# A change to a kernel

A Trainium2 kernel in raw Bass. Each change is traced through the code before it is run; then its result is given, and at the end why.

## The inputs

From the reference program:

~~~python
D_MODEL = 1024
BATCH = 1
SEQ = 1024
DEPTH = 1
A_HEADS = 4
A_HEAD_DIM = 64
A_WIDTH = A_HEADS * A_HEAD_DIM
A_DECAY_LORA = 64
A_ICL_LORA = 64
A_GATE_LORA = 128
A_LN_EPS = 64e-5
B_HEADS = 4
B_HEAD_DIM = 64
B_WIDTH = B_HEADS * B_HEAD_DIM
B_CONV = 4
B_CHUNK = 128
C_Q_HEADS = 8
C_KV_HEADS = 2
C_HEAD_DIM = 64
C_WIDTH = C_Q_HEADS * C_HEAD_DIM
C_KV_WIDTH = C_KV_HEADS * C_HEAD_DIM
WINDOW = 128
C_BLOCK = 128
N_BRANCH = 3
N_GROUPS = 4
EXPERTS_PER_GROUP = 8
N_EXPERTS = N_GROUPS * EXPERTS_PER_GROUP
TOP_K = 2
D_EXPERT = 512
MOE_BLOCK = 128
EPS = 1e-6
ADA_GATE_INIT = 0.5
A_SIZES = (A_WIDTH, A_WIDTH, A_WIDTH, A_DECAY_LORA, A_ICL_LORA, A_GATE_LORA)
A_SHIFT_WIDTH = sum(A_SIZES)
REST_SIZES = (B_WIDTH, B_WIDTH, B_WIDTH, B_WIDTH, B_HEADS, B_HEADS,
              C_WIDTH, C_KV_WIDTH, C_KV_WIDTH, N_BRANCH * D_MODEL)
N_IN = A_SHIFT_WIDTH + sum(REST_SIZES)
kernel_name = 'hybrid_rwkv7_mlstm_swa_hmoe_block'
~~~

The reference program's inputs, by name, type and shape:

~~~text
x: float32 [1, 1024, 1024]
c: float32 [1, 1024]
w_ada: float32 [1, 1024, 6144]
b_ada: float32 [1, 6144]
norm1_g: float32 [1, 1024]
norm2_g: float32 [1, 1024]
w_in: float32 [1, 1024, 5896]
mu_a: float32 [1, 1024]
w0_a: float32 [1, 256]
w2_a: float32 [1, 64, 256]
a0_a: float32 [1, 256]
a2_a: float32 [1, 64, 256]
g2_a: float32 [1, 128, 256]
kk_a: float32 [1, 256]
ka_a: float32 [1, 256]
rk_a: float32 [1, 4, 64]
lnx_g_a: float32 [1, 256]
lnx_b_a: float32 [1, 256]
conv_w_b: float32 [1, 4, 512]
conv_b_b: float32 [1, 512]
bi_b: float32 [1, 4]
bf_b: float32 [1, 4]
hn_g_b: float32 [1, 4, 64]
qn_g_c: float32 [1, 64]
kn_g_c: float32 [1, 64]
sink_c: float32 [1, 8]
w_br_a: float32 [1, 256, 1024]
w_br_b: float32 [1, 256, 1024]
w_br_c: float32 [1, 512, 1024]
w_out: float32 [1, 1024, 1024]
w_rg: float32 [1, 1024, 4]
b_rg: float32 [1, 4]
w_re: float32 [1, 1024, 32]
b_re: float32 [1, 32]
w_e_in: float32 [1, 32, 1024, 1024]
w_e_out: float32 [1, 32, 512, 1024]
~~~

## The kernel

This version passes the check below. Parts that the changes do not touch are left out, as marked.

~~~python
import concourse.bass as bass
from concourse import mybir
from contextlib import ExitStack
T, D = 1024, 1024
P = 128
NT, KT = T // P, D // P
H, N = 4, 64
CH = 8
NG, NE, TOPK, DE = 4, 32, 2, 512
CAP = 96
NX = (T * TOPK - 1) // CAP
NB = NE + NX
NBP = 56
QT = 32
EPS, A_EPS = 1e-6, 64e-5
KAPPA = 0.6065306597126334
BIG = 1e30
def hybrid_block(nc, I, out, dram):
# ... lines 19 to 25 stand in the diff
        PS = [ctx.enter_context(nc.psum_tensor(f"bank{i}", [P, 512], f32))[:, :] for i in range(8)]
        sems = {}
        def sem(name):
            if name not in sems:
                sems[name] = ctx.enter_context(nc.semaphore(name))
            return sems[name]
        def view(off, *dims):
            n = 1
            for d in dims:
                n *= d
            v = SB[:, off:off + n]
            if len(dims) == 2:
                v = v.rearrange("p (a b) -> p a b", a=dims[0])
            if len(dims) == 3:
                v = v.rearrange("p (a b c) -> p a b c", a=dims[0], b=dims[1])
            return v
# ... lines 42 to 46 left out
        TABLE, COUNTS, EXTRAS, X_TABLE = range(NT + 1, NT + 5)
# ... lines 48 to 64 left out
        KC = view(36864, 9 * P)
        VC = view(38016, 9, 2, 65)
        TMP0 = 39296
        CS = view(TMP0, 2, 9, 129)
        KK = view(TMP0 + 2322, 2, T)
        BA = view(TMP0 + 4370, 2, T)
        TMP1 = TMP0 + 6418
        RAW = [view(TMP1, 1028), view(TMP1 + 1028, 1028)]
        at = [TMP1 + 2056]
        def small(*dims):
# ... lines 75 to 77 left out
            v = view(at[0], *dims)
            at[0] += n
# ... lines 80 to 85 stand in the diff
        blk1 = small(P)
# ... lines 87 to 92 stand in the diff
        wr = small(KT, 36)
        br = small(36)
# ... lines 95 to 103 left out
        vrow = view(TMP0 + 1024, P)
# ... lines 105 to 209 left out
        r_lg = view(TMP0 + 4370, NT, 36)
        r0_ = [TMP0 + 4370 + 288]
        def rtmp(*dims):
            n = 1
            for d in dims:
                n *= d
            v = view(r0_[0], *dims)
            r0_[0] += n
            assert r0_[0] <= TMP1 + 1056
            return v
        r_gmx, r_gsum, r_l1, r_l2, r_te, r_w1, r_w2 = (rtmp(NT) for _ in range(7))
        r_gx, r_gv, r_gm, r_ga = rtmp(NG), rtmp(1), rtmp(NG), rtmp(NT, NG)
        r_v, r_rank = rtmp(NT, TOPK), rtmp(NT, TOPK)
        r_m, r_em, r_t = rtmp(NT, TOPK, NE), rtmp(NE), rtmp(TOPK, NE)
        r_mem, r_pre = rtmp(2, NE), rtmp(NT, NE)
# ... lines 225 to 231 stand in the diff
        def rank_bank(t):
# ... lines 233 to 239 stand in the diff
        WE = [[view(12288 * s + 4096 * j, 4, 1024) for j in range(3)] for s in range(2)]
        WX = [view(32768, 4, 1024), view(24576, 4, 1024), view(28672, 4, 1024)]
# ... lines 242 to 253 stand in the diff
            return nc.tensor.matmul(o, l, r, start=start, stop=stop)
        V, A, G, E = nc.vector, nc.scalar, nc.gpsimd, nc.tensor
        TT, TS, STT = V.tensor_tensor, V.tensor_scalar, V.scalar_tensor_tensor
# ... lines 257 to 261 left out
        w_brc = I["w_br_c"][0].rearrange("(a i q) n -> a q i n", a=2, q=N)
        x_t = I["x"][0].rearrange("(t p) n -> t p n", p=P)
# ... lines 264 to 270 stand in the diff
                ap = ap[0] if ap.shape[0] == 1 else ap.rearrange("a b -> (a b)")
            return ap.rearrange("(k p) -> k p", p=P)
# ... lines 273 to 277 left out
        for k, name in enumerate(("qn_g_c", "kn_g_c")):
# ... lines 279 to 290 left out
        slot_target = []
        for r in range(4):
# ... lines 293 to 299 stand in the diff
            (lnxg, I["lnx_g_a"].to_broadcast([P, 256])), (lnxb, I["lnx_b_a"].to_broadcast([P, 256])),
            (hng, I["hn_g_b"].rearrange("a h n -> a (h n)").to_broadcast([P, 256])),
# ... lines 302 to 304 left out
            (br[:, 0:4], I["b_rg"].to_broadcast([P, 4])), (br[:, 4:36], I["b_re"].to_broadcast([P, 32])),
            (sinkr, I["sink_c"].to_broadcast([P, CH])),
# ... lines 307 to 309 left out
        def _(sp):
# ... lines 311 to 321 left out
            def weights(r):
                if r == 1:
                    sp.wait_ge(sem("ada_sum"), 4)
                if r >= 2:
                    sp.wait_ge(sem("proj"), (8, 18)[r - 2])
# ... lines 327 to 343 left out
            def columns(dst, o, c):
                sp.dma_start(dst, w_in[:, :, ds(o + P * c, P)]).then_inc(sem("fill_w"), 16)
            def fill_columns(f):
                sp.dma_start(FWS[f % 2], w_in[:, :, ds((0, OFF_G)[f // NT] + P * (f % NT), P)]).then_inc(s_fill[f % 2], 16)
            def first_gate(c):
                sp.wait_ge(sem("ga_out"), 2 * c)
                sp.dma_start(ga_d[ds(c - 1, 1)].rearrange("o p n -> (o p) n"), ga_o).then_inc(sem("part_st"), 16)
            sp.wait_ge(sem("proj"), 26)
            fill_columns(0)
            fill_columns(1)
            sp.wait_ge(sem("proj"), 34)
# ... lines 355 to 361 left out
            sp.dma_start(FW, w_in[:, :, ds(OFF_G + 2 * D, P)]).then_inc(sem("small_in"), 16)
            first_gate(NT - 1)
            def weights_c(c, first=False):
                if not first:
                    columns(FW, OFF_G + 2 * D, c)
                for a in range(2):
                    sp.dma_start(FWC[64 * a:64 * a + 64], w_brc[a, :, :, ds(P * c, P)]).then_inc(sem("fill_w"), 16)
            def weights_b(c):
                sp.dma_start(FWB, w_in[:, :, ds(OFF_G + D + P * c, P)]).then_inc(sem("fill_wb"), 16)
                sp.dma_start(FBB, w_brb[:, :, ds(P * c, P)]).then_inc(sem("fill_wb"), 16)
# ... lines 372 to 384 left out
            for i in range(4):
                sp.dma_start(HT[:, 2 * i:2 * i + 2], ga_d[2 * i:2 * i + 2].rearrange("c p n -> p c n")).then_inc(m_in[i][0], 16)
# ... lines 387 to 389 left out
            sp.dma_start(gt1, gates_d[0:1, :].to_broadcast([P, D])).then_inc(sem("gate_in"), 16)
            sp.dma_start(gtb, I["b_ada"][:, 2 * D:3 * D].to_broadcast([P, D])).then_inc(sem("gate_in"), 16)
            for dst, src in ((gt2, gates_d[1:2, :]), (gt2b, I["b_ada"][:, 5 * D:6 * D])):
                sp.dma_start(dst[0:CAP, :], src[:, 0:768].to_broadcast([CAP, 768])).then_inc(sem("gate_in"), 16)
                for t in range(3):
                    sp.dma_start(dst[CAP:P, ts(t, 256)], src[:, 768:D].to_broadcast([QT, 256])).then_inc(sem("gate_in"), 16)
            def w_in_half(e, s, j):
                sp.dma_start(WE[s][j], I["w_e_in"][0, ds(e, 1), 512 * j:512 * j + 512, :]
                             .rearrange("a (p k) n -> p (a k) n", p=P)).then_inc(sem(f"win{s}{j}_in"), 16)
            def w_out_of(e, s):
                sp.dma_start(WE[s][2], I["w_e_out"][0, ds(e, 1)]
                             .rearrange("a (p k) n -> p (a k) n", p=P)).then_inc(sem(f"wout{s}_in"), 16)
# ... lines 402 to 417 left out
            for n, v in enumerate((sh2, sc2)):
                sp.dma_start(mods_d[n].rearrange("(k p) -> p k", p=P), v, allow_slow_non_contiguous=True).then_inc(sem("gate_in"), 16)
# ... lines 420 to 430 left out
            sp.wait_ge(sem("xs0_in"), 16)
# ... lines 432 to 459 left out
            sp.wait_ge(sem("router_dve"), EXTRAS)
            n_extra = sp.value_load(i_ex[0:1, NX:NX + 1], min_val=0, max_val=NX)
            sp.wait_ge(sem("y"), 2 * NE)
            with sp.If(n_extra > 0):
                with sp.Fori(0, NX) as j:
                    with sp.If(n_extra > j):
                        e = sp.value_load(i_ex[0:1, ds(j, 1)], min_val=0, max_val=NE - 1)
                        sp.wait_ge(sem("extra_go"), j + 1)
                        for k in range(2):
                            sp.dma_start(WE[0][k], I["w_e_in"][0, ds(e, 1), 512 * k:512 * k + 512, :]
                                         .rearrange("a (p k) n -> p (a k) n", p=P)).then_inc(sem("extra_w"), 16)
                        sp.dma_start(WE[0][2], I["w_e_out"][0, ds(e, 1)]
                                     .rearrange("a (p k) n -> p (a k) n", p=P)).then_inc(sem("extra_w"), 16)
                    with sp.Else():
# ... lines 474 to 479 stand in the diff
            def link(ins):
                chain[0] += 1
                ins.then_inc(sem("pool_step"), 1)
                pool.wait_ge(sem("pool_step"), chain[0])
# ... lines 484 to 521 left out
            link(G.memset(KC[:, 0:P], 0.0))
# ... lines 523 to 526 left out
            link(G.iota(i_tok, pattern=[[P, NT]], base=0, channel_multiplier=1))
            G.memset(eps24, 1e-24).then_inc(sem("setup_pool"), 1)
            pool.wait_ge(s_slot[0], slot_target[0])
            for i in range(4):
# ... lines 531 to 540 stand in the diff
                    pool.wait_ge(sem("b_num"), c)
                    pool.wait_ge(sem("b_wv"), c)
                G.tensor_copy(b_q, QK[:, 0:2, ts(c, P)])
                G.tensor_copy(b_v[:, :, 0:64], VO[:, ds(c, 1), 0:256].rearrange("p o (h n) -> p (o h) n", h=H))\
# ... lines 545 to 549 left out
            def attn(c, first=False):
                if not first:
                    pool.wait_ge(sem("c_scores"), c)
                G.tensor_copy(c_k, KC[:, ds(P * c, 2 * P)])
                G.tensor_copy(c_q, QC[:, :, ts(c, P)]).then_inc(sem("mix_staged"), 1)
            attn(0, True)
            with pool.Fori(1, NT) as c:
                attn(c)
            for c in range(NT):
                pool.wait_ge(sem("b_exp"), c + 1)
                G.tensor_tensor(b_e, b_e, U.unsqueeze(1).to_broadcast([P, H, P]), ALU.mult).then_inc(sem("b_masked"), 1)
                if c < NT - 1:
                    staged(c + 1)
            def by_tile(v):
# ... lines 564 to 570 stand in the diff
                    pool.wait_ge(sem("a_tr"), c)
                    pool.wait_ge(sem("a_lo"), 12 * c)
                G.tensor_copy(a_v, PA[:, 4:6, ts(c, P)]).then_inc(sem("mix_staged"), 1)
            def tmix(c, first=False):
# ... lines 575 to 581 left out
                for q in range(6):
                    for b in halves:
                        G.tensor_tensor(a_lo[q][b], a_sm[b, :, 0, b], lvl[b, q, b].unsqueeze(1).to_broadcast([N, H, N]),
# ... lines 585 to 615 left out
            for rows in e_xs:
                link(G.memset(rows, 0.0))
            pool.wait_ge(sem("router_dve"), TABLE)
            pool.wait_ge(sem("xn_st0"), 16 * NT // 2)
            pool.wait_ge(sem("xn_st1"), 16 * NT // 2)
            def gather(e, s, wait):
                if wait:
                    G.tensor_copy(i_ix[s], i_tab[:, ds(e, 1)]).then_inc(sem("ix_set"), 1)
                    pool.wait_ge(sem("ix_set"), e - 1)
                    pool.wait_ge(sem("xs_used"), e - 1)
                pool.sem_inc(sem("gather_go"), 1)
                pool.indirect_dma_start(out=e_xs[s][0:CAP], out_offset=None, in_=xn_d,
                                        in_offset=bass.IndirectOffsetOnAxis(ap=(i_ix[s] if wait else i_tab[:, e:e + 1])[0:CAP], axis=0),
                                        bounds_check=T - 1, oob_is_err=False)\
# ... lines 630 to 639 stand in the diff
            with pool.If(n_extra > 0):
                pool.wait_ge(sem("router_dve"), X_TABLE)
# ... lines 642 to 647 stand in the diff
                        pool.indirect_dma_start(out=e_xs[1][0:CAP], out_offset=None, in_=xn_d,
# ... lines 649 to 669 stand in the diff
            pe.wait_ge(sem("vecs_in"), 16 * len(vec_rows))
# ... lines 671 to 728 left out
            def group(width, operands, ready=None):
# ... lines 730 to 737 left out
                ins.then_inc(sem("proj"), 1)
# ... lines 739 to 975 left out
            def tmix(c, first=False):
# ... lines 977 to 1031 left out
                for h in range(H):
                    a, p = h % 2, h // 2
                    rows = slice(64 * a, 64 * a + 64)
                    mm(PS[3][rows, ts(p, P)], a_WU[:, h, 0:N], a_sm[:, h, 1, :])
                    ins = mm(PS[4][rows, ts(p, N)], a_WU[:, h, 0:N], a_tok[:, 0, ts(h, N)])
                for h in range(H):
                    a, p = h % 2, h // 2
                    rows = slice(64 * a, 64 * a + 64)
# ... lines 1040 to 1096 left out
            def ranks(t):
                pe.wait_ge(sem("router_dve"), t + 1)
# ... lines 1099 to 1104 left out
                mm(o, ones, r_pre[:, t], False, True).then_inc(sem("r_rank"), 1)
# ... lines 1106 to 1138 left out
            mm(PS[5][:, 0:NE], ones, r_pre[:, NT - 1], False, True).then_inc(sem("r_rank"), 1)
            table(NT - 1)
            pe.wait_ge(sem("router_dve"), COUNTS)
# ... lines 1142 to 1164 left out
            def step(e, s, w, turn):
                pe.wait_ge(sem(f"win{w}0_in"), 16 * turn + 16)
# ... lines 1167 to 1169 left out
                pe.wait_ge(sem(f"win{w}1_in"), 16 * turn + 16)
                first(s, WE[w], 1).then_inc(sem("win_used"), 1)
            def close(e, w, turn, hT=e_hT):
                pe.wait_ge(sem("e_hT"), e + 1)
                pe.wait_ge(sem(f"wout{w}_in"), 16 * turn + 16)
                pe.wait_ge(sem("y_out"), 2 * e)
                second(WE[w], hT)
            pe.wait_ge(sem("xs0_in"), 16)
# ... lines 1178 to 1196 left out
            pe.wait_ge(sem("y_out"), 4)
# ... lines 1198 to 1205 left out
            pe.wait_ge(sem("router_dve"), EXTRAS)
            n_extra = pe.value_load(i_ex[0:1, NX:NX + 1], min_val=0, max_val=NX)
            with pe.If(n_extra > 0):
# ... lines 1209 to 1213 left out
                pe.wait_ge(sem("router_dve"), X_TABLE)
                with pe.Fori(0, NX) as j:
                    with pe.If(n_extra > j):
# ... lines 1217 to 1225 left out
                        pe.wait_ge(sem("y_out"), 2 * (NE + j))
# ... lines 1227 to 1232 left out
        def _(act):
            chain = [0]
            def link(ins):
                chain[0] += 1
                ins.then_inc(sem("act_step"), 1)
                act.wait_ge(sem("act_step"), chain[0])
# ... lines 1239 to 1250 left out
            A.activation(ss[:, 0:4], ss[:, 0:4], ACT.Sqrt, scale=1.0 / D, bias=EPS).then_inc(sem("x_ss"), 1)
            act.wait_ge(sem("setup_dve"), VECS)
            link(A.activation(cond, cond, ACT.Silu))
            A.activation(condb, cond.unsqueeze(2).to_broadcast([P, 8, 32]), ACT.Copy).then_inc(sem("setup_act"), 1)
# ... lines 1255 to 1257 left out
            A.activation(ss[:, 4:8], ss[:, 4:8], ACT.Sqrt, scale=1.0 / D, bias=EPS).then_inc(sem("x_ss"), 1)
# ... lines 1259 to 1275 left out
            def bank():
                act.wait_ge(sem("proj"), g[0] + 1)
# ... lines 1278 to 1297 left out
            def row(n):
# ... lines 1299 to 1305 left out
                act.dma_start(gates_d[n // 2:n // 2 + 1, ts(n % 2, 512)], rowb[0:1, :]).then_inc(sem("row_out"), 16)
# ... lines 1307 to 1352 left out
            def filled(c, half):
# ... lines 1354 to 1356 left out
                A.activation(RAW[0][:, ds(3 + 512 * half, 512)], (PS[1], PS[7])[half], ACT.Copy).then_inc(sem("pa_out"), 1)
# ... lines 1358 to 1443 left out
            def y_out(c):
                act.wait_ge(sem("mix_yT"), 2 * NT + c + 1)
                A.activation(PA[:, 0:2, ts(c, P)], PS[0][:, 0:256].rearrange("p (a n) -> p a n", a=2), ACT.Copy)\
                    .then_inc(sem("mix_done"), 1)
# ... lines 1448 to 1485 left out
            for t in range(NT):
# ... lines 1487 to 1491 left out
                A.activation(ss[:, t:t + 1], ss[:, t:t + 1], ACT.Sqrt, scale=1.0 / D, bias=EPS).then_inc(sem("o_ss"), 1)
# ... lines 1493 to 1502 left out
            act.wait_ge(sem("router_dve"), TABLE)
            def xT_out(e, s, ks=KT):
                act.wait_ge(sem("xs_used"), e + 1)
                for k in range(ks):
                    ins = A.activation(e_xT[s][:, k, :], PS[k // 4][:, ts(k % 4, CAP)], ACT.Identity,
# ... lines 1508 to 1514 left out
            def silu(e, first=False):
                act.wait_ge(sem("win_used"), e + 1)
                if not first:
                    act.wait_ge(sem("e_act"), e)
# ... lines 1519 to 1571 stand in the diff
            with act.Else():
                act.nop()
            act.sem_inc(sem("extra_end"), 1)
            for t in range(NT):
                act.wait_ge(sem("f_sum"), t + 1)
# ... lines 1577 to 1579 left out
        def _(dve):
            chain = [0]
            dsem = sem("dve_step")
            def link(ins):
                chain[0] += 1
                ins.then_inc(dsem, 1)
                dve.wait_ge(dsem, chain[0])
# ... lines 1587 to 1602 left out
            def norms(n):
                dve.wait_ge(sem("x_ss"), n + 1)
                link(V.reciprocal(rstd[:, 4 * n:4 * n + 4], ss[:, 4 * n:4 * n + 4]))
                for t in range(4 * n, 4 * n + 4):
                    TS(XB[t], XB[t], rstd[:, t:t + 1], None, ALU.mult).then_inc(sem("x_norm"), 1)
# ... lines 1608 to 1635 left out
            for half in range(2):
                for k in K_DVE:
                    h = HT[:, k, ts(half, 512)]
                    TS(h, h, sc1[:, k:k + 1], sh1[:, k:k + 1], ALU.mult, ALU.add).then_inc(sem("xT_v"), 1)
# ... lines 1640 to 1670 left out
            STT(g48(g_ax), gif[:, :, 4:8], -1.0, gif[:, :, 4:8], ALU.mult, ALU.max).then_inc(sem("gates_dve"), 1)
            dve.wait_ge(sem("gates_act"), G_LN)
            STT(g48(g_lf), gif[:, :, 4:8], 0.0, g48(g_t), ALU.min, ALU.subtract).then_inc(sem("gates_dve"), 1)
# ... lines 1674 to 1681 left out
            TS(g_D[0:32, :], ident[0:32, 0:32], g_cm[0:32, 127:128], None, ALU.mult).then_inc(sem("gates_dve"), 1)
# ... lines 1683 to 1695 left out
            TS(g_mr[0:32, :], g_cm[0:32, :], g_mc[0:32, 0:1], None, ALU.max).then_inc(sem("gates_dve"), 1)
# ... lines 1697 to 1703 left out
            def weighted(c):
                dve.wait_ge(sem("mix_staged"), NT + c + 1 if c else 1)
                TT(b_wv, b_v, bc(g_w[:, ts(c, 4)], 65), ALU.mult).then_inc(sem("b_wv"), 1)
# ... lines 1707 to 1721 left out
            def attn_scaled(c):
                for n in range(2):
# ... lines 1724 to 1727 left out
                    TT(c_sc[:, heads, :], c_sc[:, heads, :], bc(c_sum[:, heads], 2 * P), ALU.mult).then_inc(sem("c_scaled"), 1)
            def attn(c):
# ... lines 1730 to 1736 left out
                STT(PA[:, c], PA[:, c], mu[:, c:c + 1], RAW[0][:, 3:3 + T], ALU.mult, ALU.add).then_inc(sem("a_shift"), 1)
# ... lines 1738 to 1744 left out
            def middles(c):
# ... lines 1746 to 1749 left out
                TT(a_sgt, a_sgt, CS[:, :, ds(c + 1, 1), 64].rearrange("p a o -> p (a o)"), ALU.add).then_inc(sem("a_nb"), 1)
# ... lines 1751 to 1761 left out
            def keyed(q):
# ... lines 1763 to 1769 left out
                TS(KK[:, p, hs], PA[:, 2 + p, hs], kkc[:, p:p + 1], None, ALU.mult).then_inc(sem("a_kk"), 1)
# ... lines 1771 to 1779 left out
            def mlstm(c):
# ... lines 1781 to 1804 left out
                for h in range(H):
                    a, p = h % 2, h // 2
                    rows = slice(64 * a, 64 * a + 64)
# ... lines 1808 to 1823 left out
                lk(TT(b_hh, b_h[:, :, 0:64], bc(b_rd, 64), ALU.mult))
                lk(TT(b_sq, b_hh, b_hh, ALU.mult))
                lk(V.tensor_reduce(out=b_ms, in_=b_sq, axis=AX, op=ALU.add))
                TS(b_ms, b_ms, 1.0 / N, EPS, ALU.mult, ALU.add).then_inc(sem("root_asked"), 1)
# ... lines 1828 to 1831 left out
                lk(TT(b_hh, b_hh, bc(b_ms, 64), ALU.mult))
                lk(TT(b_hh, b_hh, hng.rearrange("p (h n) -> p h n", h=H), ALU.mult))
                TT(b_hh, b_hh, VO[:, ds(c, 1), 256:512].rearrange("p o (h n) -> p (o h) n", h=H), ALU.mult).then_inc(sem("mix_y"), 1)
                if 1 <= c <= 4:
                    dve.wait_ge(sem("a_ss"), c)
# ... lines 1837 to 1843 stand in the diff
                dve.wait_ge(sem("fill"), F_A + 8 * c + 2 * n + 2)
# ... lines 1845 to 1851 left out
            def tmix(c, first=False):
# ... lines 1853 to 1856 left out
                idb = id64.unsqueeze(1).to_broadcast([P, H, N])
# ... lines 1858 to 1912 left out
                for h in range(H):
                    a, p = h % 2, h // 2
                    rows = slice(64 * a, 64 * a + 64)
# ... lines 1916 to 1939 left out
            TT(r_lg, wr, bc(sh2, 36), ALU.mult).then_inc(sem("setup_dve"), 1)
            dve.wait_ge(sem("setup_dve"), WR_SHIFT)
            TT(wr, wr, bc(sc2, 36), ALU.mult).then_inc(sem("setup_dve"), 1)
# ... lines 1943 to 1954 left out
            def router(t):
# ... lines 1956 to 1960 left out
                STT(r_lg[:, t, :], PS[6][:, 0:36], rstd[:, t:t + 1], br, ALU.mult, ALU.add).then_inc(sem("r_lg"), 1)
            def route(t):
# ... lines 1963 to 1969 left out
                for a, l in enumerate((r_l1, r_l2)):
                    v = r_v[:, t, a:a + 1]
                    link(V.tensor_reduce(out=l[:, t:t + 1], in_=r_em, axis=AX, op=ALU.max))
                    link(STT(r_t[:, 0], r_em, l[:, t:t + 1], r_io, ALU.is_ge, ALU.mult))
                    link(V.tensor_reduce(out=v, in_=r_t[:, 0], axis=AX, op=ALU.max))
                    link(TS(r_m[:, t, a], r_io, v, None, ALU.is_equal))
                    if a == 0:
                        link(STT(r_em, r_m[:, t, 0], -2 * BIG, r_em, ALU.mult, ALU.add))
                if t >= 2:
                    dve.wait_ge(sem("r_rank"), t - 1)
                TT(r_mem[:, t % 2], r_m[:, t, 0], r_m[:, t, 1], ALU.add).then_inc(sem("router_dve"), 1)
                if t < NT - 1:
                    dve.wait_ge(sem("router_dve"), t + 1)
                    link(TT(r_pre[:, t + 1], r_pre[:, t], r_mem[:, t % 2], ALU.add))
            def place(t):
                dve.wait_ge(sem("r_rank"), t + 1)
                if t >= 2:
# ... lines 1987 to 1999 stand in the diff
                    route(t - 1)
# ... lines 2001 to 2013 left out
                TS(o_n[t % 2].rearrange("p (j k q) -> p j k q", j=2, k=4), o_x[t % 2].rearrange("p (j q k) -> p j k q", j=2, k=4),
# ... lines 2015 to 2017 left out
            router(NT - 1)
# ... lines 2019 to 2025 stand in the diff
            TT(r_te, r_l2, r_l1, ALU.subtract).then_inc(sem("r_arg"), 1)
            dve.wait_ge(sem("r_exp"), 2)
            link(V.tensor_reduce(out=r_gsum, in_=r_ga, axis=AX, op=ALU.add))
            link(TS(r_w2, r_te, 1.0, None, ALU.add))
# ... lines 2030 to 2033 left out
            def blocks_known():
                dve.wait_ge(sem("router_dve"), COUNTS)
                link(TS(r_nx, r_cnt, float(CAP), None, ALU.is_gt))
                for m in range(2, (T - 1) // CAP + 1):
                    link(STT(r_nx, r_cnt, float(CAP * m), r_nx, ALU.is_gt, ALU.add))
                link(V.tensor_tensor_scan(out=r_cum, data0=ones[:, 0:NE], data1=r_nx, initial=0.0, op0=ALU.mult, op1=ALU.add))
                link(TT(r_ov, r_cum, r_nx, ALU.subtract))
                link(TT(r_ov, r_ov, r_io, ALU.add))
                link(TS(r_ov, r_ov, -1.0, None, ALU.add))
                link(TT(x_m, r_m, r_ov.unsqueeze(1).unsqueeze(1).to_broadcast([P, NT, TOPK, NE]), ALU.mult))
                link(V.tensor_reduce(out=r_over, in_=x_m, axis=AX, op=ALU.add))
                link(TS(r_own, r_v, -1.0, float(NE), ALU.mult, ALU.add))
                link(TS(r_div, r_rank, float(CAP), None, ALU.is_ge))
                link(TT(r_over, r_over, r_div, ALU.mult))
                for m in range(2, (T - 1) // CAP + 1):
                    link(STT(r_div, r_rank, float(CAP * m), r_div, ALU.is_ge, ALU.add))
# ... lines 2050 to 2058 stand in the diff
                link(V.tensor_reduce(out=r_exs[:, 0:NX], in_=r_ex, axis=AX, op=ALU.add))
                link(TS(r_exs[:, 0:NX], r_exs[:, 0:NX], float(NE - 1), None, ALU.min))
                link(V.tensor_copy(r_exs[:, NX:NX + 1], r_cum[:, NE - 1:NE]))
                V.tensor_copy(i_ex, r_exs).then_inc(sem("router_dve"), 1)
            def blocks_table():
                TS(r_own, r_own, float(-NE), None, ALU.add).then_inc(sem("x_step"), 1)
                dve.wait_ge(sem("x_step"), 1)
                for a, (hot, into) in enumerate(((x_hot, x_in), (x_hot2, x_in2))):
# ... lines 2067 to 2076 stand in the diff
                    dve.wait_ge(sem("e_hT"), e)
                for r in range(3):
                    ins = TT(e_h[:, r, :], e_g[:, r, :], E_GU[r][:, P:2 * P], ALU.mult)
                ins.then_inc(sem("e_act"), 1)
            def y_out(e, s, wait):
                for u in range(2):
                    dve.wait_ge(sem("y"), 2 * e + u + 1)
# ... lines 2084 to 2090 stand in the diff
                    dve.wait_ge(sem("win_used"), used)
                for t in range(3):
                    rows = e_xs[s][ts(t, QT), :].rearrange("p (k b n) -> p k b n", b=4, n=QT)
                    for b in range(4):
                        ins = V.transpose(e_xT[s][ts(b, QT), :, ts(t, QT)], rows[:, :, b, :])
                ins.then_inc(sem("xs_used"), 1)
            def turn_h(e, again=True, hT=e_hT):
# ... lines 2098 to 2100 left out
                for t in range(3):
                    for q in range(4):
                        r, c = (q, t) if q < 3 else (t, 3)
                        ins = V.transpose(hT[ts(q, QT), :, ts(t, QT)],
                                          e_h[ts(c, QT), r, :].rearrange("p (n k) -> p k n", k=4))
# ... lines 2106 to 2108 left out
            for k in range(4, KT):
                ins = TS(e_xT[0][:, k, :], PS[1][:, ts(k - 4, CAP)], sc2e[:, k:k + 1], sh2e[:, k:k + 1], ALU.mult, ALU.add)
# ... lines 2111 to 2116 left out
            y_out(0, 0, None)
            turn_h(1)
            turn_x(3, 1, 1, 2)
            activate(2)
            y_out(1, 1, None)
# ... lines 2122 to 2138 stand in the diff
                pair(i)
            blocks_known()
# ... lines 2141 to 2152 stand in the diff
                blocks_table()
                with dve.Fori(0, NX) as j:
                    with dve.If(n_extra > j):
# ... lines 2156 to 2158 left out
                        y_out(NE + j, 0, None)
                    with dve.Else():
                        dve.nop()
            with dve.Else():
# ... lines 2163 to 2170 stand in the diff
    import numpy as np
    import concourse.bacc as bacc
# ... lines 2173 to 2177 left out
        arrays[f"in_{name}"] = a
        I[name] = nc.dram_tensor(f"in_{name}", a.shape, mybir.dt.from_np(a.dtype), kind="ExternalInput").ap()
# ... lines 2180 to 2186 stand in the diff
    r = run_bass_kernel_spmd(nc, [arrays], core_ids=[0])
    return r.results[0]["out_0"]
~~~

## The check

Each version is built for the chip and then run in the instruction-level simulator with its race detector on. The run must end, and the outputs must be finite and agree with the reference within bounds. A version can fail by a data race, a semaphore race, a deadlock, NaN or inf, wrong values, a read of memory that it has not written, or a refusal by the build. The simulator fills memory that was never written with NaN and refuses most reads of bytes that still belong to an earlier tile.

## Change 1, to the kernel above

~~~diff
--- before.py
+++ after.py
@@ -19,7 +19,7 @@
     f32, i32 = mybir.dt.float32, mybir.dt.int32
     ALU, ACT, AX = mybir.AluOpType, mybir.ActivationFunctionType, mybir.AxisListType.X
     ds, ts = bass.ds, bass.ts
-    x1_d, xn_d, yslot_d, gates_d, ga_d, mods_d = dram
+    x1_d, xn_d, ytok_d, gates_d, ga_d, mods_d = dram
     ctx = ExitStack()
     with ctx:
         SB = ctx.enter_context(nc.sbuf_tensor("arena", [P, 52992], f32))[:, :]
@@ -80,6 +80,7 @@
             assert at[0] <= 52992, at[0]
             return v
         ident, ones = small(P), small(P)
+        e_y1 = view(at[0], D)
         msk = small(4, P)
         sU, U = msk[:, 0, :], msk[:, 1, :]
         dist = small(2, 2 * P)
@@ -87,6 +88,7 @@
         hd2 = small(2)
         id64 = small(N)
         lvl = small(7, P)
+        e_hTl = view(at[0], 4, CAP)
         lnxg, lnxb, hng = small(256), small(256), small(256)
         w2a2 = small(256)
         g2s = small(256)
@@ -225,7 +227,7 @@
         x_m = view(r0_[0], NT, TOPK, NE)
         r_hot, r_in = rtmp(2, TOPK, P), rtmp(2, TOPK, NE)
         r_cnt, r_nx, r_cum, r_ov, r_io = (rtmp(NE) for _ in range(5))
-        r_i4, r_iP, r_tok = rtmp(NG), rtmp(P), rtmp(NT)
+        r_i4, r_iP, r_tok = rtmp(NG), rtmp(P), rtmp(NT, TOPK)
         r_own, r_over, r_div = (rtmp(NT, TOPK) for _ in range(3))
         r_ex, r_exs = rtmp(NX, NE), rtmp(NX + 1)
         x_hot, x_in = view(29184, NT, P), view(30208, NT, NX)
@@ -233,7 +235,8 @@
             return PS[6][:, 64:64 + NE] if t < NT - 2 else PS[4 * (t - NT + 2)][:, 0:NE]
         x_hot2, x_in2 = view(30720, NT, P), view(31744, NT, NX)
         sb_i = ctx.enter_context(nc.sbuf_tensor("ints", [P, 160], i32))[:, :]
-        i_tok, i_s1, i_s2 = (sb_i[:, 8 * k:8 * k + 8] for k in range(3))
+        i_tok, i_dst, i_dstx = sb_i[:, 0:8], sb_i[:, 8:8 + NE], sb_i[:, 122:122 + NX]
+        i_dx = [sb_i[:, 144 + k:145 + k] for k in range(3)]
         i_tab = sb_i[:, 40:40 + NBP]
         i_ex = sb_i[:, 100:100 + NX + 1]
         i_ix = [sb_i[:, 152:153], sb_i[:, 153:154], sb_i[:, 154:155]]
@@ -242,12 +245,11 @@
         e_xs = [view(TMP0 + 2322 + D * s, D) for s in range(2)]
         e_xT = [view(TMP0 + KT * CAP * s, KT, CAP) for s in range(2)]
         e_h, e_hT, e_g = view(36864, 3, P), view(37248, 4, CAP), view(37632, 3, P)
-        e_hTl = view(38784, 4, CAP)
-        e_y = [view(38016, 768), view(TMP0 + 1536, 768)]
+        e_y = [view(38016, D), e_y1]
         E_GU = [PS[3], PS[4], PS[7]]
         gt2, gt2b = view(TMP1 + 1056, 768), view(38912, 768)
         f_x = [view(12288 + 1024 * t, D) for t in range(NT)]
-        f_y = [[view(2048 * i, D), view(2048 * i + 1024, D)] for i in range(4)]
+        f_y = [view(2048 * t if t < 6 else 20480 + 2048 * (t - 6), TOPK, D) for t in range(NT)]
         def bc(ap, n):
             return ap.unsqueeze(2).to_broadcast([ap.shape[0], ap.shape[1], n])
         def mm(o, l, r, start=True, stop=True):
@@ -264,7 +266,7 @@
         out_t = out[0].rearrange("(t p) n -> t p n", p=P)
         x1_t = x1_d.rearrange("(t p) n -> t p n", p=P)
         xn_t = xn_d.rearrange("(t p) n -> t p n", p=P)
-        ys_b = yslot_d.rearrange("(b p) n -> b p n", p=CAP)
+        y_t = ytok_d.rearrange("(a t p) n -> t p a n", a=TOPK, p=P)
         OFF_QK, OFF_VO, OFF_IF, OFF_QC, OFF_KC, OFF_G = 1024, 1536, 2048, 2056, 2568, 2824
         def as_rows(ap):
             while len(ap.shape) > 1:
@@ -293,7 +295,7 @@
             slot_count[r % 2] += 16 * len(slot_loads(r))
             slot_target.append(slot_count[r % 2])
         s_slot = [sem("weights_slot0"), sem("weights_slot1")]
-        fy_in = [(sem("fy_in0"), 0), (sem("fy_in1"), 0), (sem("xs0_in"), 16 * (NE // 2)), (sem("xs1_in"), 16 * (NE // 2))]
+        fy_in = [(sem("fy_in0"), 0), (sem("fy_in1"), 0), (sem("rows_in2"), 16), (sem("rows_in3"), 16)]
         m_in = [(sem("wide_in0"), 80), (sem("wide_in1"), 80), (s_slot[0], slot_target[2]), (s_slot[1], slot_target[3])]
         smalls = [
             (bif[:, 0:4], I["bi_b"].to_broadcast([P, 4])), (bif[:, 4:8], I["bf_b"].to_broadcast([P, 4])),
@@ -474,6 +476,13 @@
                         sp.nop()
             with sp.Else():
                 sp.nop()
+            sp.wait_ge(sem("extra_end"), 1)
+            for a in range(2):
+                sp.wait_ge(sem(f"y_st{a}"), 16 * NE // 2)
+            for t in range(NT):
+                if t >= 4:
+                    sp.wait_ge(fy_in[t % 4][0], fy_in[t % 4][1] + 16)
+                sp.dma_start(f_y[t], y_t[t]).then_inc(fy_in[t % 4][0], 16)
         @block.gpsimd
         def _(pool):
             chain = [0]
@@ -531,10 +540,6 @@
                 G.tensor_copy(RING[0][:, :, ts(i, P)].rearrange("p k (a n) -> p k a n", a=2),
                               QW.rearrange("p k (a i n) -> p k a i n", a=2, i=4)[:, :, :, i])\
                     .then_inc(sem("setup_pool"), 1)
-            pool.wait_ge(sem("proj"), 8)
-            for b in range(NE, NB):
-                pool.dma_start(ys_b[b].rearrange("p (a n) -> p a n", a=8), KC[0:CAP, 0:P].unsqueeze(1).to_broadcast([CAP, 8, P]))\
-                    .then_inc(sem("slots_zero"), 16)
             pool.wait_ge(sem("c_normed"), 5)
             def staged(c):
                 if c:
@@ -564,7 +569,6 @@
                 return v.rearrange("p (t n) -> p t n", n=P)
             def add_to(dst, v):
                 return G.tensor_tensor(dst, dst, by_tile(v), ALU.add)
-            pool.wait_ge(sem("slots_zero"), 16 * NX)
             pool.wait_ge(sem("b_k"), NT)
             def staged(c):
                 if c:
@@ -630,10 +634,38 @@
                     .then_inc(sem(f"xs{s}_in"), 16)
             gather(0, 0, False)
             gather(1, 1, False)
-            with pool.Fori(1, NE // 2) as i:
-                for s in range(2):
-                    pool.wait_ge(sem(f"xs{s}_in"), 16 * i)
-                    gather(2 * i + s, s, True)
+            def scatter(y, ix, stored):
+                pool.sem_inc(sem("gather_go"), 1)
+                pool.indirect_dma_start(out=ytok_d, out_offset=bass.IndirectOffsetOnAxis(ap=ix[0:CAP], axis=0), in_=y[0:CAP, :],
+                                        in_offset=None, bounds_check=TOPK * T - 1, oob_is_err=False).then_inc(stored, 16)
+            def scatter_of(e, s, stored):
+                if stored is not None:
+                    pool.wait_ge(sem(f"y_st{s}"), stored)
+                G.tensor_copy(i_dx[s], i_dst[:, ds(e, 1)]).then_inc(sem("dx_set"), 1)
+                pool.wait_ge(sem("dx_set"), e + 1)
+                pool.wait_ge(sem("y_out"), 2 * e + 2)
+                scatter(e_y[s], i_dx[s], sem(f"y_st{s}"))
+            def next_gather(e, s, turn):
+                pool.wait_ge(sem(f"xs{s}_in"), 16 * turn)
+                gather(e, s, True)
+            next_gather(2, 0, 1)
+            next_gather(3, 1, 1)
+            pool.wait_ge(sem("router_dve"), COUNTS)
+            next_gather(4, 0, 2)
+            scatter_of(0, 0, None)
+            next_gather(5, 1, 2)
+            scatter_of(1, 1, None)
+            next_gather(6, 0, 3)
+            with pool.Fori(1, NE // 2 - 3) as i:
+                e = 2 * i
+                scatter_of(e, 0, 16 * i)
+                next_gather(e + 5, 1, i + 2)
+                scatter_of(e + 1, 1, 16 * i)
+                next_gather(e + 6, 0, i + 3)
+            scatter_of(NE - 6, 0, 16 * (NE // 2 - 3))
+            next_gather(NE - 1, 1, NE // 2 - 1)
+            for e in range(NE - 5, NE):
+                scatter_of(e, e % 2, 16 * (e // 2))
             pool.wait_ge(sem("router_dve"), EXTRAS)
             n_extra = pool.value_load(i_ex[0:1, NX:NX + 1], min_val=0, max_val=NX)
             pool.wait_ge(sem("xs_used"), NE)
@@ -642,6 +674,7 @@
                 with pool.Fori(0, NX) as j:
                     with pool.If(n_extra > j):
                         pool.wait_ge(sem("extra_go"), j + 1)
+                        G.tensor_copy(i_dx[2], i_dstx[:, ds(j, 1)])
                         G.tensor_copy(i_ix[2], i_tab[:, ds(NE + j, 1)]).then_inc(sem("ix_set"), 1)
                         pool.wait_ge(sem("ix_set"), NE - 1 + j)
                         pool.sem_inc(sem("gather_go"), 1)
@@ -649,21 +682,13 @@
                                                 in_offset=bass.IndirectOffsetOnAxis(ap=i_ix[2][0:CAP], axis=0),
                                                 bounds_check=T - 1, oob_is_err=False)\
                             .then_inc(sem("extra_xs"), 16)
+                        pool.wait_ge(sem("y_out"), 2 * (NE + j) + 2)
+                        scatter(e_y[0], i_dx[2], sem("y_stx"))
+                        pool.wait_ge(sem("y_stx"), 16 * j + 16)
                     with pool.Else():
                         pool.nop()
             with pool.Else():
                 pool.nop()
-            pool.wait_ge(sem("slots_zero"), 16 * NX)
-            pool.wait_ge(sem("extra_end"), 1)
-            for s in range(2):
-                pool.wait_ge(sem(f"y_st{s}"), 32 * NE // 2)
-            for t in range(NT):
-                if t >= 4:
-                    pool.wait_ge(sem("f_sum"), t - 3)
-                for k, ix in enumerate((i_s1, i_s2)):
-                    pool.indirect_dma_start(out=f_y[t % 4][k], out_offset=None, in_=yslot_d,
-                                            in_offset=bass.IndirectOffsetOnAxis(ap=ix[:, t:t + 1], axis=0))\
-                        .then_inc(fy_in[t % 4][0], 16)
         @block.tensor
         def _(pe):
             pe.wait_ge(sem("setup_pool"), IDENT)
@@ -1519,53 +1544,36 @@
                 for r in range(3):
                     ins = A.activation(e_g[:, r, :], E_GU[r][:, 0:P], ACT.Silu)
                 ins.then_inc(sem("e_silu"), 1)
-            def store_rows(b, y, stored):
-                rows = ys_b[ds(b, 1)].rearrange("o p n -> (o p) n")
-                act.dma_start(rows[0:CAP, 0:768], y[0:CAP, :]).then_inc(stored, 16)
-                act.dma_start(rows[0:CAP, 768:D].rearrange("(t p) n -> p t n", p=QT),
-                              y[CAP:P, :].rearrange("p (t n) -> p t n", t=3)).then_inc(stored, 16)
-            def store(e, s):
-                act.wait_ge(sem("y_out"), 2 * e + 2)
-                store_rows(e, e_y[s], sem(f"y_st{s}"))
             act.wait_ge(sem("gate_in"), 160 + 64)
             xT_out(0, 0, 4)
             modulate(1, 1)
             silu(0, True)
             silu(1)
             modulate(2, 0)
-            store(0, 0)
             silu(2)
             modulate(3, 1)
-            store(1, 1)
             silu(3)
             modulate(4, 0)
-            store(2, 0)
             with act.Fori(2, NE // 2) as i:
                 e = 2 * i
                 silu(e)
                 modulate(e + 1, 1)
-                store(e - 1, 1)
                 silu(e + 1)
                 with act.If(i < NE // 2 - 1):
                     modulate(e + 2, 0)
                 with act.Else():
                     act.nop()
-                store(e, 0)
             act.wait_ge(sem("router_dve"), EXTRAS)
             n_extra = act.value_load(i_ex[0:1, NX:NX + 1], min_val=0, max_val=NX)
-            act.wait_ge(sem("slots_zero"), 16 * NX)
-            store(NE - 1, 1)
             with act.If(n_extra > 0):
                 for s in range(2):
-                    act.wait_ge(sem(f"y_st{s}"), 32 * NE // 2)
+                    act.wait_ge(sem(f"y_st{s}"), 16 * NE // 2)
                 act.sem_inc(sem("extra_go"), 1)
                 with act.Fori(0, NX) as j:
                     with act.If(n_extra > j):
                         xT_out(NE + j, 1)
                         silu(NE + j)
-                        act.wait_ge(sem("y_out"), 2 * (NE + j) + 2)
-                        store_rows(NE + j, e_y[0], sem("y_stx"))
-                        act.wait_ge(sem("y_stx"), 32 * j + 32)
+                        act.wait_ge(sem("y_stx"), 16 * j + 16)
                         act.sem_inc(sem("extra_go"), 1)
                     with act.Else():
                         act.nop()
@@ -1837,7 +1845,6 @@
                     TS(k_rn[c - 1], PS[4], 1e-24, None, ALU.max).then_inc(sem("a_kkn"), 1)
             for c in range(NT):
                 mlstm(c)
-            dve.wait_ge(sem("slots_zero"), 16 * NX)
             dve.wait_ge(sem("a_prep"), 1)
             chain0 = chain[0]
             def gated(c, n, first=False):
@@ -1987,13 +1994,14 @@
                     dve.wait_ge(sem("r_tab"), t - 1)
                 rank = rank_bank(t).unsqueeze(1).to_broadcast([P, TOPK, NE])
                 link(TT(r_t, r_m[:, t], rank, ALU.mult))
-                TS(r_in[:, t % 2], r_m[:, t], r_tok[:, t:t + 1], None, ALU.mult)
+                TT(r_in[:, t % 2], r_m[:, t], bc(r_tok[:, t], NE), ALU.mult)
                 link(V.tensor_reduce(out=r_rank[:, t], in_=r_t, axis=AX, op=ALU.add))
                 TT(r_hot[:, t % 2], r_iP.unsqueeze(1).to_broadcast([P, TOPK, P]), bc(r_rank[:, t], P), ALU.is_equal)\
                     .then_inc(sem("r_hot"), 1)
             V.memset(r_pre[:, 0], 0.0)
             dve.wait_ge(sem("setup_pool"), R_IOTAP)
-            link(TS(r_tok, i_tok, float(-T), None, ALU.add))
+            TS(r_tok[:, :, 0], i_tok, float(-2 * T), None, ALU.add)
+            link(TS(r_tok[:, :, 1], i_tok, float(-T), None, ALU.add))
             for t in range(NT):
                 if t:
                     router(t - 1)
@@ -2019,7 +2027,9 @@
             route(NT - 1)
             place(NT - 1)
             dve.wait_ge(sem("r_tab"), NT)
-            TS(i_tab[:, 0:NE], PS[7][:, 0:NE], float(T), None, ALU.add).then_inc(sem("router_dve"), 1)
+            link(TS(r_cum, PS[7][:, 0:NE], float(-T), float(T), ALU.is_lt, ALU.mult))
+            STT(i_tab[:, 0:NE], PS[7][:, 0:NE], float(T), r_cum, ALU.add, ALU.add).then_inc(sem("router_dve"), 1)
+            TS(i_dst, PS[7][:, 0:NE], float(2 * T), None, ALU.add)
             dve.wait_ge(sem("r_rank"), NT + 1)
             V.tensor_copy(r_cnt, PS[5][:, 0:NE]).then_inc(sem("router_dve"), 1)
             TT(r_ga, r_lg[:, :, 0:NG], bc(r_gmx, NG), ALU.subtract).then_inc(sem("r_arg"), 1)
@@ -2050,9 +2060,6 @@
                 link(TT(r_own, r_own, r_over, ALU.add))
                 link(TT(r_own, r_own, r_div, ALU.add))
                 link(STT(r_rank, r_div, -float(CAP), r_rank, ALU.mult, ALU.add))
-                link(STT(r_div, r_own, float(CAP), r_rank, ALU.mult, ALU.add))
-                for a, isl in enumerate((i_s1, i_s2)):
-                    V.tensor_copy(isl, r_div[:, :, a])
                 for j in range(NX):
                     ins = TS(r_ex[:, j, :], r_cum, float(j), None, ALU.is_le)
                 link(ins)
@@ -2067,10 +2074,12 @@
                     TT(hot, r_iP.unsqueeze(1).to_broadcast([P, NT, P]), bc(r_rank[:, :, a], P), ALU.is_equal)
                     TT(into, r_iP[:, 0:NX].unsqueeze(1).to_broadcast([P, NT, NX]), bc(r_own[:, :, a], NX), ALU.is_equal)                        .then_inc(sem("x_step"), 1)
                     dve.wait_ge(sem("x_step"), a + 2)
-                    ins = TT(into, into, bc(r_tok, NX), ALU.mult)
+                    ins = TT(into, into, bc(r_tok[:, :, a], NX), ALU.mult)
                 ins.then_inc(sem("r_hot"), 1)
                 dve.wait_ge(sem("r_tab"), NT + 1)
-                TS(i_tab[:, NE:NBP], PS[7][:, 0:NBP - NE], float(T), None, ALU.add).then_inc(sem("router_dve"), 1)
+                link(TS(r_cum[:, 0:NX], PS[7][:, 0:NX], float(-T), float(T), ALU.is_lt, ALU.mult))
+                TS(i_dstx, PS[7][:, 0:NX], float(2 * T), None, ALU.add)
+                STT(i_tab[:, NE:NB], PS[7][:, 0:NX], float(T), r_cum[:, 0:NX], ALU.add, ALU.add).then_inc(sem("router_dve"), 1)
             def activate(e, turned=True):
                 dve.wait_ge(sem("e_silu"), e + 1)
                 if turned:
@@ -2084,7 +2093,9 @@
                     if u == 0 and wait is not None:
                         dve.wait_ge(sem(f"y_st{s}"), wait)
                     cols = slice(512 * u, 512 * u + (512, 256)[u])
-                    TT(e_y[s][:, cols], PS[5 + u][:, 0:(512, 256)[u]], gt2[:, cols], ALU.mult).then_inc(sem("y_out"), 1)
+                    for r in ((0, 1), (2,))[u]:
+                        TT(e_y[s][ts(r, QT), 768:D], PS[5 + u][CAP:P, ts(r % 2, 256)], gt2[CAP:P, ts(r, 256)], ALU.mult)
+                    TT(e_y[s][0:CAP, cols], PS[5 + u][0:CAP, 0:(512, 256)[u]], gt2[0:CAP, cols], ALU.mult).then_inc(sem("y_out"), 1)
             def turn_x(e, s, turn, used):
                 dve.wait_ge(sem(f"xs{s}_in"), 16 * turn + 16)
                 if used is not None:
@@ -2122,17 +2133,17 @@
             turn_h(2)
             turn_x(4, 0, 2, 3)
             activate(3)
-            y_out(2, 0, 32)
+            y_out(2, 0, 16)
             turn_h(3)
             turn_x(5, 1, 2, 4)
             def pair(i):
                 e = 2 * i
                 activate(e)
-                y_out(e - 1, 1, 32 * (i - 1))
+                y_out(e - 1, 1, 16 * (i - 1))
                 turn_h(e)
                 turn_x(e + 2, 0, i + 1, e + 1)
                 activate(e + 1)
-                y_out(e, 0, 32 * i)
+                y_out(e, 0, 16 * i)
                 turn_h(e + 1)
                 turn_x(e + 3, 1, i + 1, e + 2)
             with dve.Fori(2, NE // 4) as i:
@@ -2141,12 +2152,12 @@
             with dve.Fori(NE // 4, NE // 2 - 1) as i:
                 pair(i)
             activate(NE - 2)
-            y_out(NE - 3, 1, 32 * (NE // 2 - 2))
+            y_out(NE - 3, 1, 16 * (NE // 2 - 2))
             turn_h(NE - 2)
             activate(NE - 1)
             turn_h(NE - 1, False, e_hTl)
-            y_out(NE - 2, 0, 32 * (NE // 2 - 1))
-            y_out(NE - 1, 1, 32 * (NE // 2 - 1))
+            y_out(NE - 2, 0, 16 * (NE // 2 - 1))
+            y_out(NE - 1, 1, 16 * (NE // 2 - 1))
             dve.wait_ge(sem("router_dve"), EXTRAS)
             n_extra = dve.value_load(i_ex[0:1, NX:NX + 1], min_val=0, max_val=NX)
             with dve.If(n_extra > 0):
@@ -2163,8 +2174,8 @@
                 dve.nop()
             dve.wait_ge(sem("gate_in"), 160 + 64 + 16 * NT)
             for t in range(NT):
-                y0, y1 = f_y[t % 4]
-                dve.wait_ge(fy_in[t % 4][0], fy_in[t % 4][1] + 32 * (t // 4) + 32)
+                y0, y1 = f_y[t][:, 0], f_y[t][:, 1]
+                dve.wait_ge(fy_in[t % 4][0], fy_in[t % 4][1] + 16 * (t // 4) + 16)
                 link(STT(f_x[t], y0, w1[:, t:t + 1], f_x[t], ALU.mult, ALU.add))
                 STT(f_x[t], y1, w2[:, t:t + 1], f_x[t], ALU.mult, ALU.add).then_inc(sem("f_sum"), 1)
 def kernel(**inputs):
@@ -2180,7 +2191,7 @@
     f32, i32 = mybir.dt.float32, mybir.dt.int32
     out = nc.dram_tensor("out_0", (1, T, D), f32, kind="ExternalOutput").ap()
     dram = [nc.dram_tensor(n, s, d, kind="Internal").ap() for n, s, d in (
-        ("x1", (T, D), f32), ("xnorm", (T, D), f32), ("y_slots", (NB * CAP, D), f32),
+        ("x1", (T, D), f32), ("xnorm", (T, D), f32), ("y_rows", (TOPK * T, D), f32),
         ("gate_rows", (2, D), f32),
         ("first_gate", (KT, P, T), f32), ("mods", (2, D), f32))]
     hybrid_block(nc, I, out, dram)
~~~

### Trace

1. The hunks in order:
- `yslot_d` becomes `ytok_d`, declared (2048, 1024).
- `e_y1` lies over `msk` and `dist`; `e_hTl` lies over `lnxg` and part of `lnxb`.
- `r_tok` becomes [NT, TOPK].
- Integer columns `i_dst`, `i_dstx` and `i_dx` replace `i_s1` and `i_s2`.
- `e_y` widens to 1024; `f_y` becomes eight buffers; `y_t` replaces `ys_b`; `fy_in` names `rows_in2` and `rows_in3` with base 16.
- SP loads the final rows.
- Pool loses zeroing and the `slots_zero` waits, gains scatters interleaved with gathers, and loses the final gathers.
- Act loses its stores.
- DVE changes its `slots_zero` wait, table decoding, `y_out`, the `y_st` counts and the final waits.

2. Integer space. NX = 2047//96 = 21 and NB = 53. Columns are `i_tok` 0:8, `i_dst` 8:40, `i_tab` 40:96, `i_ex` 100:122, `i_dstx` 122:143, `i_dx` 144:147 and `i_ix` 152:155. None meet.

3. Temporary space. `rtmp` may use 7474-4658 = 2816 columns. The sum is 56+41+32+608+320+640+160+(4+128+16)+48+672+22 = 2747. This is 69 columns, or 276 bytes, below the limit. `x_m` has 512 columns and lies exactly over `r_hot`, leaving `r_tok` alone.

4. Are the decoded indices right? First choices enter as tok-2048, second choices as tok-1024, empty slots as 0. The scatter index adds 2048: tok, 1024+tok, and 2048, which `bounds_check=TOPK * T - 1` drops. The gather index adds 1024 and another 1024 when v < -1024: first choice tok, second choice tok, empty 1024, dropped. Edges: first choice of token 1023 is -1025, below -1024; second choice of token 0 is -1024, not below. The fp32 values are exact, and `bc(r_tok[:, t], NE)` has shape [P, 2, 32].

5. Who orders the reads of PS[7]? DVE reads it for `r_cum`, `i_tab` and `i_dst`, and only afterwards increments to COUNTS with the `r_cnt` copy. PE has `pe.wait_ge(sem("router_dve"), COUNTS)` before the hidden expert lines, and Pool waits COUNTS before scatter 0. `i_dst` is therefore covered although it follows the TABLE increment. For extras, `i_dstx` precedes the X_TABLE increment that Pool awaits. `NE:NB` is 21 wide, matching `0:NX`. `r_cum` is linked before its reader, and its last older use, the copy into `r_exs`, is past.

6. Is the new `y_out` legal and complete? The 128 PSUM rows hold rows 0..95 for columns 0..767 and, in rows 96..127, three groups of 32 tokens for columns 768..1023. For u=0 groups 0 and 1 come from PS[5] columns 0 and 256; for u=1 group 2 comes from PS[6] column 0. Targets are partitions 0, 32 and 64, columns 768:1024. Gate slices use partitions 96:128, where SP loads the 768:D gate three times. One input is PSUM and one SBUF, both starting in quadrant 3; by the Trainium skill's VectorE page, a changed output quadrant only holds an instruction, and a hang needs two SBUF inputs in different quadrants. The counted instruction is last in each half. All [96, 1024] bytes are written.

7. Aliases. `e_y[0]` covers 38016:39040 and meets `gt2b` at 38912. `gt2b` is the bias for `gt2`, which `y_out` reads finished, and `e_xT[0]` at 39296 already overlies its tail. The sum itself is in hidden lines. `msk` and `dist` total 512+512 = 1024, exactly `e_y1`; `blk1` begins behind it. The rank matmuls precede `r_tab` NT, awaited by DVE before the experts, and the mixers that use the masks precede routing. `e_hTl` takes 384 columns of `lnxg`/`lnxb`, norm constants of the finished mixer. No printed expert line reads these.

8. Scatter counts. Scatters 0 and 1 need no earlier store. Trip i=1: scatter 2 waits `y_st0` 16, gather 7 waits `xs1_in` 48 after gathers 1, 3, 5; scatter 3 waits 16; gather 8 waits 64 after 0, 2, 4, 6. Middle trip i=6: scatter 12 waits 96, gather 17 waits 128, gather 18 waits 144. Last trip i=12: scatters 24 and 25, gathers 29 and 30. The tail has scatter 26 at 208, gather 31 at 240, then scatters 27..31, the last at 240. `dx_set` is e+1 each time. Only one scatter per `y_st` semaphore is in flight, so its sixteen increments cannot be mixed with another's.

9. Can Pool and DVE block each other? `y_out(2, 0, 16)` needs scatter 0, which follows gather 4 only; gather 4 needs `xs_used` 3. `turn_x(5)` needs gather 5, whose `xs_used` 4 comes from `turn_x(3)`. In pair(2), `y_out(3)` needs scatter 1, then `turn_x(6)` needs gather 6 (`xs_used` 5, met), then `y_out(4, 0, 32)` needs scatter 2. Pair(3) repeats with scatters 3 and 4 and gathers 8 and 9. At the end `y_out(29, 1, 224)` needs scatter 27, behind gather 31, which needs `xs_used` 30 from `turn_x(29)`. `y_out(30)` and `y_out(31)` need 240 each: scatters 28 and 29. The order advances on every trip.

10. Extras. Act waits 256 on both stores before `extra_go`. Pool copies `i_dx[2]` and then `i_ix[2]` on one FIFO engine, each core reading its own partitions; `ix_set` is 30+j+1 = NE-1+j. The scatter waits both halves of block NE+j, and `y_stx` is awaited before `i_dx[2]` or `e_y[0]` is reused. Act meets the same count, then lets the next block go.

11. DRAM coverage and overlap. Every token-choice pair has one rank, in a base or an extra block, so all 2048 rows are written once. Do scatters on `y_st0` and `y_st1`, unordered with each other, collide? Their valid indices are distinct and empties are dropped, so no bytes coincide. The Trainium skill warns of repeated destination rows; none repeat.

12. Final rows. SP waits `extra_end` and 256 on both stores. `f_y` 0..5 fill 0:12288, tiles 6 and 7 fill 20480:24576, and `f_x` fills 12288:20480. All expert matmuls reading those weights precede the last `y_out`. `y_t[t]` is [P, 2, 1024], rows t*128+p and 1024+t*128+p, matching the choices. For t=0 DVE awaits 16, for t=4 32, with SP waiting 16 before the second load. For t=2 the value is 32, right only if `rows_in2` stands at 16 already; its earlier use is in omitted lines.

13. Removed waits. `slots_zero` protected DMA reads of `KC`, and those DMAs are gone with every printed wait on it. Pool's `proj` 8 went too; `c_normed` 5 follows and depends on later projection and attention work. `link` counts itself, so the removed links shift no constant. Whether a hidden line awaits `gather_go` cannot be told.

14. Weighing. No printed line gives a certain failure. The riskiest new access is the scatter into `ytok_d` from reused `e_y` and `i_dx`, closed by `pool.wait_ge(sem("y_out"), 2 * e + 2)` and the `y_st` waits. What remains is the hidden `rows_in2` base and how concurrent indirect writes are judged. The forecast is a pass.

Verdict before the run: it passes the check (chance of passing: 75 in 100).

### Result

The version deadlocked.

~~~text
DeadlockException: Deadlock detected!
simulate(): machine quiescent with 17 timeline(s) still parked — deadlock:
  core 0 I-10610: parked on SemWait { wait: SyncWait { sync_type: semaphore, id: 254, ant_name: Some("dve_step"), wait_mode: sem_ge_imm, wait_value: Some(569), wait_reg: None }, receive_overhead_ns: 7 }
  core 0 I-10647: parked on SemWait { wait: SyncWait { sync_type: semaphore, id: 97, ant_name: Some("barrier_Pool_Activation_PE_DVE_SP_release"), wait_mode: sem_ge_imm, wait_value: Some(1), wait_reg: None }, receive_overhead_ns: 12 }
  core 0 I-10651: parked on SemWait { wait: SyncWait { sync_type: semaphore, id: 97, ant_name: Some("barrier_Pool_Activation_PE_DVE_SP_release"), wait_mode: sem_ge_imm, wait_value: Some(1), wait_reg: None }, receive_overhead_ns: 0 }
[cut]
~~~

## Trying a fix

The printed part of the message, which is cut, names `dve_step` at 569 first; its two 97 lines are end-barrier waits. `link` adds to `chain[0]` while the code is built, whether or not the instruction runs. Step 13 overlooks that. Change 1 puts `link(TS(r_cum[:, 0:NX], ...` into `blocks_table`, which stands inside the DVE's `If(n_extra > 0)`. With no extra block it is skipped, so `dve_step` stays one below the next count, likely the first `link(STT(f_x[t], ...` of the final loop. The repair here orders `r_cum` before its reader without an increment of `dve_step` in the branch. `x_step` already does so there: it reaches 1, then 2 and 3 in the two passes, so the new step takes 4. No other link that the change adds is conditional.

~~~diff
--- before.py
+++ after.py
@@ -2078,5 +2078,6 @@
                 ins.then_inc(sem("r_hot"), 1)
                 dve.wait_ge(sem("r_tab"), NT + 1)
-                link(TS(r_cum[:, 0:NX], PS[7][:, 0:NX], float(-T), float(T), ALU.is_lt, ALU.mult))
+                TS(r_cum[:, 0:NX], PS[7][:, 0:NX], float(-T), float(T), ALU.is_lt, ALU.mult).then_inc(sem("x_step"), 1)
+                dve.wait_ge(sem("x_step"), 4)
                 TS(i_dstx, PS[7][:, 0:NX], float(2 * T), None, ALU.add)
                 STT(i_tab[:, NE:NB], PS[7][:, 0:NX], float(T), r_cum[:, 0:NX], ALU.add, ALU.add).then_inc(sem("router_dve"), 1)
~~~

With no link in the branch, the built count and the executed count agree on either path, so the final sums can proceed. The wait for 4 follows three printed increments of `x_step` and its own, and it still orders `r_cum` before the `i_tab` write. No space or new semaphore is needed. The remaining risk is a fault behind the deadlock, chiefly the base of 16 for `rows_in2` and `rows_in3`; a pass is likely. Chance of passing: 82 in 100.

The patched version passed the check.

The run confirms that the deadlock is gone and that the `rows_in2` risk did not materialise; the patched version was not run on a chip. The patch cures the fault: neither path now leaves `dve_step` behind the built count, and nothing of the change is given up. Had the branch been taken, the added `link` would have made its increment and met its count, so the pass of a version that differs only there shows that this input skips the branch. The run therefore does not exercise the new wait for 4 or the extra scatters.

## Why change 1 failed

A count fixed at build time may be awaited after a runtime branch only if every path makes the increments that the build counted; the code of `link` shows this. Before the change `blocks_table()` held no `link`: its steps used `x_step`, with counts fixed inside the function (1, then `a + 2`). A chip run of the failing version with no extra blocks would hang too (not run), since its semaphore would miss the same increment.

The trace in hindsight. Step 13 is where the reasoning went wrong: "`link` counts itself, so the removed links shift no constant." What it says of the removed link is true, because that link stood in the unconditional `blocks_known()`. The premise holds only where each built `link` also runs, and the step never applied it to the link added in `blocks_table()`.

Step 5 passed the line with "`r_cum` is linked before its reader", which checks the data order but not the branch. Step 10 traced extras only with the branch taken; no step took `n_extra` = 0 through DVE.

The printed code showed it: `chain[0] += 1` with `dve.wait_ge(dsem, chain[0])`, the call of `blocks_table()` under `with dve.If(n_extra > 0):`, and the `link` in the final loop. The sums of step 3 and the scatter counts of step 8 recount correctly. Step 14's "No printed line gives a certain failure" falls with step 13 for any input without extra blocks.

To carry over. When an edit adds a self-counting helper such as `link` inside a runtime `If` or loop, follow every path, the skipped one included, and compare the build-time counter with the semaphore at the next wait after it.
